# A change to a kernel

A Trainium2 kernel in Tile for eight cores. Each change is traced through the code before it is run; then its result is given, and at the end why.

## The inputs

From the reference program:

~~~python
D_MODEL = 1024
BATCH = 1
SEQ = 1024
DEPTH = 2
DEC_BATCH = 1
DEC_SEQ = 512
PAST_LEN = 128
N_META = 16
HEAD_DIM = 64
BLOCK = 128
WINDOW = 128
ROPE_THETA = 10000.0
EPS = 1e-6
NEG_INF = -1e30
A_WIDTH = D_MODEL // 2
A_HEADS = A_WIDTH // HEAD_DIM
A_KV_HEADS = A_HEADS // 4
A_GROUP = A_HEADS // A_KV_HEADS
B_WIDTH = D_MODEL - A_WIDTH
B_VDIM = 2 * HEAD_DIM
B_HEADS = B_WIDTH // B_VDIM
MIX_WIDTH = A_WIDTH + B_WIDTH
A_Q = A_HEADS * HEAD_DIM
A_KV = A_KV_HEADS * HEAD_DIM
B_QK = 2 * B_HEADS * HEAD_DIM
IN_SIZES = (A_Q, A_KV, A_KV, A_WIDTH, B_QK, B_QK, B_WIDTH, B_WIDTH)
IN_WIDTH = A_Q + 2 * A_KV + A_WIDTH + 2 * B_QK + 2 * B_WIDTH
kernel_name = 'hymba_style_window_gqa_diff_attn_encoder'
_drawn_inputs = setup_float32
def setup_float32(seed: int = 0) -> dict:
    key = jax.random.key(0)
    ks = jax.random.split(key, 14)
    f32 = jnp.float32
    return {
        'x_prompt': jax.random.normal(ks[0], (BATCH, SEQ, D_MODEL), f32),
        'x_sample': jax.random.normal(ks[1], (DEC_BATCH, DEC_SEQ, D_MODEL), f32),
        'meta_tokens': jax.random.normal(ks[2], (N_META, D_MODEL), f32),
        'w_in': jax.random.normal(ks[3], (DEPTH, D_MODEL, IN_WIDTH), f32) * D_MODEL ** -0.5,
        'w_out': jax.random.normal(ks[4], (DEPTH, MIX_WIDTH, D_MODEL), f32) * MIX_WIDTH ** -0.5,
        'pre_norm_g': 1.0 + 0.02 * jax.random.normal(ks[5], (DEPTH, D_MODEL), f32),
        'post_norm_g': 1.0 + 0.02 * jax.random.normal(ks[6], (DEPTH, D_MODEL), f32),
        'sink_logits': 0.5 * jax.random.normal(ks[7], (DEPTH, A_HEADS), f32),
        'lambda_q1': 0.1 * jax.random.normal(ks[8], (DEPTH, HEAD_DIM), f32),
        'lambda_k1': 0.1 * jax.random.normal(ks[9], (DEPTH, HEAD_DIM), f32),
        'lambda_q2': 0.1 * jax.random.normal(ks[10], (DEPTH, HEAD_DIM), f32),
        'lambda_k2': 0.1 * jax.random.normal(ks[11], (DEPTH, HEAD_DIM), f32),
        'subln_g': 1.0 + 0.02 * jax.random.normal(ks[12], (DEPTH, B_VDIM), f32),
    }
def setup_float32(seed=0):
    import zlib
    import numpy as np
    out = dict(_drawn_inputs(seed))
    spreads = {}
    factors = {}
    for name, (base, spread) in spreads.items():
        noise = np.random.default_rng([zlib.crc32(name.encode()), seed]).standard_normal(out[name].shape)
        drawn = base * np.exp(spread * noise) if base else spread * noise
        out[name] = __import__('jax').numpy.asarray(drawn.astype(out[name].dtype))
    for name, factor in factors.items():
        out[name] = (out[name] * factor).astype(out[name].dtype)
    return out
def setup_inputs():
    return {k: jnp.asarray(v).astype(jnp.bfloat16) for k, v in setup_float32(0).items()}
~~~

## The kernel

This version passes the check below. Parts that the changes do not touch are left out, as marked.

~~~python
import math
from contextlib import ExitStack
import numpy as np
import ml_dtypes
import concourse.bass as bass
from concourse import mybir
from concourse.libnrt import PhysicalAddress, get_dma_mask_from_physical, logical_to_physical_core_id
F32 = mybir.dt.float32
BF = mybir.dt.bfloat16
ALU = mybir.AluOpType
ACTF = mybir.ActivationFunctionType
AX = mybir.AxisListType
# ... lines 13 to 63 left out
def emit(tc, ins, outs, tabs, safe, flag):
    tab_d, cst_d, mm_d = tabs
    nc = tc.nc
    V, A, P, G = nc.vector, nc.scalar, nc.tensor, nc.gpsimd
# ... lines 68 to 75 left out
    with tc.sbuf_pool(name="const", bufs=1) as cp, \
# ... lines 77 to 84 left out
        def misc(name, dt=F32):
            return pp.tile([128, 512 if dt == F32 else 1024], dt, name=name, tag="misc", bufs=1)
        A.preload_act_table_set(LOADSETS)
        with tc.manual_schedule():
            ends = {}
            def open_gather():
                ends["P"] = wp.tile([128, 8, 1024], BF, name="ea", tag="w_aq")
                ends["S"] = wp.tile([64, 8, 1024], BF, name="eb", tag="w_ag") if safe else wp.tile([128, 4, 1024], BF, name="eb", tag="w_bk")
# ... lines 93 to 119 left out
            def count():
                okb = ap.tile([128, 8], BF, name="okb")
                V.tensor_copy(okb[:], oka[:, :, 0])
                pf = misc("pflag")
# ... lines 124 to 206 left out
            epst = cp.tile([128, 2], F32, name="epst")
            V.memset(epst[:, 0:1], EPS)
            V.memset(epst[:, 1:2], 1.0)
# ... lines 210 to 213 left out
            def vectors(r0, r1):
                pv = misc(f"pvec{r0}", BF)
# ... lines 216 to 239 left out
            PAs = {s: ap.tile([128, FS[s] // 16 if s == "P" else 4, 3, 128], BF, name=f"PA{s}") for s in "PS"}
# ... lines 241 to 246 left out
            for s, x, n in (("S", xb, 68), ("P", xa, 128)):
# ... lines 248 to 254 left out
                A.activation(sq[s][:], ptv, ACTF.Square)
                V.tensor_tensor(hT[s][:], ptv, g_b, ALU.mult)
                V.tensor_copy(xT[s][:], ptv)
            def rsqrt(out, in_, n, nparts=128, tmp=None):
                t = out if tmp is None else tmp
                A.activation(t, in_, ACTF.Ln, bias=epst[0:nparts, 0:1], scale=1.0 / n)
                A.activation(out, t, ACTF.Exp, scale=-0.5)
# ... lines 262 to 266 left out
            def small_vectors():
# ... lines 268 to 274 left out
                A.activation(lsum[:], lsum[:], ACTF.Exp)
# ... lines 276 to 279 left out
            rstd, cs, rtk, ys = {}, {}, {}, {}
            def layer(l, tail=None):
                if tail:
                    oP, g1, ogA, owner_diff0, owner_TB0 = tail
                def prenorm(s, l=l):
                    F = FS[s]
                    pss = misc(f"pss{s}{l}")
# ... lines 287 to 306 left out
                def rope(src, n, outf, s, name):
                    F = FS[s]
                    raw = dp.tile([128, 4, F], BF, name=name + "raw", tag="raw" + s)
                    A.activation(raw[:, 0:src.shape[1], :], src, ACTF.Copy)
# ... lines 311 to 321 left out
                if True:
# ... lines 323 to 329 left out
                    done = {}
                    def stage_kv(s):
                        t = proj(big(f"pkv{s}{l}")[:, 0, :], W["kv", l], 2 if s == "S" else 1, s)
                        F = FS[s]
                        def out_ak(t1, t2, raw):
                            akc = dp.tile([128, F], BF, name=f"akc{s}{l}", tag=f"akc{s}", bufs=1)
                            V.tensor_tensor(akc[:], t1[:, 0, :], t2[:, 0, :], ALU.add)
                            V.tensor_copy(sndk[s][0:64, 0:4, :], akc[0:64, :].unsqueeze(1).to_broadcast([64, 4, F]))
                            V.tensor_copy(sndk[s][0:64, 4:8, :], akc[64:128, :].unsqueeze(1).to_broadcast([64, 4, F]))
                            if s == "S":
                                avc = dp.tile([128, F], BF, name=f"avc{l}", tag="avc", bufs=1)
                                V.tensor_tensor(avc[:], raw[:, 1, :], rstd[s], ALU.mult)
                                V.tensor_copy(sav[:, 0:4, :], avc[0:64, :].unsqueeze(1).to_broadcast([64, 4, F]))
                                V.tensor_copy(sav[:, 4:8, :], avc[64:128, :].unsqueeze(1).to_broadcast([64, 4, F]))
                                a2a(rav[:], sav[:])
                        return rope(t, 1, out_ak, s, f"ak{s}{l}")
                    def stage_bk(s):
                        t = proj(big(f"pbk{s}{l}")[:, 0, :], W["bk", l], 4, s)
                        def out_bk(t1, t2, raw):
                            V.tensor_tensor(sndk[s][64:128, 0::2, :], t1[0:64], t2[0:64], ALU.add)
                            done["k", s] = V.tensor_tensor(sndk[s][64:128, 1::2, :], t1[64:128], t2[64:128], ALU.add)
                            a2a(K[s][:], sndk[s][:])
                        return rope(t, 4, out_bk, s, f"bk{s}{l}")
                    def stage_q(s, h):
                        nm = "aq" if h == 0 else "bq"
                        t = proj(big(f"pq{h}{s}{l}")[:, 0, :], W[nm, l], 4, s)
                        def out_q(t1, t2, raw):
                            for e in range(2):
                                r = slice(64 * e, 64 * e + 64)
                                done["q" + str(h), s] = V.tensor_tensor(sndq[s][64 * h:64 * h + 64, e::2, :], t1[r], t2[r], ALU.add)
                            r = slice(64 * h, 64 * h + 64)
                            a2a(Q["AB"[h], s][r], sndq[s][r])
                        return rope(t, 4, out_q, s, f"q{h}{s}{l}")
                    def stage_v(s):
                        t = big(f"pv{s}{l}")
                        F = FS[s]
                        if s == "S":
                            tv = proj(t[:, 0, :], W["bv", l], 4, s)
                        else:
                            for k in range(8):
                                P.matmul(t[:, 1, 0:128], hT[s][:, k, :], W["kv", l][:, k, 128:256], start=(k == 0), stop=(k == 7))
                            for k in range(8):
                                P.matmul(t[:, 0, :], hT[s][:, k, :], W["bv", l][:, k, :], start=(k == 0), stop=(k == 7))
                        def fin():
                            if s == "S":
                                V.tensor_tensor(sbv[:, 0::2, :], tv, rstd[s].unsqueeze(1).to_broadcast([128, 4, F]), ALU.mult)
                                done["v", s] = V.tensor_copy(sbv[:, 1::2, :], sbv[:, 0::2, :])
                                a2a(rbv[:], sbv[:])
                                return
                            sv = sndv[:].rearrange("p (a b) f -> p a b f", b=4)
                            avt = t[:, 1, 0:128].rearrange("p (a d) -> p a d", d=64).unsqueeze(2).to_broadcast([128, 2, 4, 64])
                            A.activation(sv[:, :, :, 129:193], avt, ACTF.Copy, scale=rtk[s])
                            bvt = t[:, 0, :].rearrange("p (a d) -> p a d", d=128)
                            A.activation(sndv[:, 0::2, 0:128], bvt, ACTF.Copy, scale=rtk[s])
                            done["v", s] = V.tensor_copy(sndv[:, 1::2, 0:128], sndv[:, 0::2, 0:128])
                            a2a(rvP[:], sndv[:])
                        return fin
                    gate = {}
                    def gate_mm(s, h, pool):
                        F = FS[s]
                        box = []
                        def piece(k0, n):
                            if not box:
                                box.append(pool(f"pg{h}{s}{l}"))
                                if h == 0:
                                    gate[s] = dp.tile([128, 8, F], BF, name=f"gate{s}{l}", tag=f"gate{s}", bufs=1)
                            w = W["ag" if h == 0 else "bg", l]
                            for k in range(k0, k0 + n):
                                for i in range(4):
                                    P.matmul(box[0][:, i * F:(i + 1) * F], w[:, k, 128 * i:128 * i + 128], hT[s][:, k, :],
                                             start=(k == 0 and i == 0), stop=(k == 7), skip_group_check=True)
                        n = 2 if s == "P" else 4
                        return [lambda k0=k0: piece(k0, n) for k0 in range(0, 8, n)], box
                    def gate_fin(s, h, box):
                        F = FS[s]
                        z = dp.tile([128, 4, F], BF, name=f"z{s}{l}{h}", tag="z" + s)
                        e = dp.tile([128, 4, F], F32, name=f"e{s}{l}{h}", tag="e" + s, bufs=2 if s == "S" else 1)
                        sg = dp.tile([128, 4, F], BF, name=f"sg{s}{l}{h}", tag="sg" + s)
                        def f0():
                            t = box[0][:, 0:4 * F].rearrange("p (i t) -> p i t", t=F)
# ... lines 410 to 419 stand in the diff
                            V.tensor_tensor(gate[s][:, 4 * h:4 * h + 4, :], sg[:], z[:], ALU.mult)
                        return [f0, f1, f2, f3]
                    def gate_steps(s, h, pool=misc):
                        mm, box = gate_mm(s, h, pool)
                        fin = []
                        def f(i):
                            if not fin:
                                fin.extend(gate_fin(s, h, box))
                            fin[i]()
                        return mm + [lambda i=i: f(i) for i in range(4)]
                    Kx = ap.tile([128, 640], BF, name=f"Kx{l}", tag="Kx")
                    rvx = ap.tile([128, 640], BF, name=f"rvx{l}", tag="rvx")
                    rax = ap.tile([64, 640], BF, name=f"rax{l}", tag="rax")
                    def unpack(dst, src, n):
                        V.tensor_copy(dst[:, 0:512].rearrange("p (r t) -> p r t", t=64), src[0:n, :, 0:64])
                        V.tensor_copy(dst[:, 512:640].rearrange("p (r t) -> p r t", t=16), src[0:n, :, 52:68])
                    def unpack_S():
                        unpack(Kx, K["S"], 128)
                        unpack(rax, rav, 64)
                        unpack(rvx, rbv, 128)
                    def operands_S():
                        for j0, n in ((0, 4), (4, 1)):
                            pt = acc(f"pvt{l}{j0}", BF)
                            ptv = pt[:].rearrange("p (c t) -> p c t", t=256)
                            for i in range(n):
                                c = slice(128 * (j0 + i), 128 * (j0 + i) + 128)
                                P.transpose(ptv[:, i, 0:128], rvx[:, c], ident)
                                P.transpose(ptv[:, i, 128:192], rax[:, c], ident[0:64, 0:64])
                            if j0 == 0:
                                A.activation(VBs[:, 0:4, 0:128], ptv[:, :, 0:128], ACTF.Copy)
                                V.tensor_copy(VAs[:, 0:4, 0:64], ptv[:, :, 128:192])
                            else:
                                for i in range(2):
                                    V.tensor_scalar(VBs[:, 4 + i, 0:128], ptv[:, 0, 0:128], vm[:, i:i + 1], None, ALU.mult)
                                    V.tensor_scalar(VAs[:, 4 + i, 0:64], ptv[:, 0, 128:192], vm[:, i:i + 1], None, ALU.mult)
                    NB = {"P": 8, "S": 4}
                    def ksrc(s, j):
                        if j == NB[s]:
                            return Kx[:, 512:640]
                        return K["P"][:, j, :] if s == "P" else Kx[:, 128 * j:128 * j + 128]
                    def vsrc(h, s, j):
                        t = VAs if h == "A" else VBs
                        if j == NB[s]:
                            return t[:, 4 + (s == "S"), :]
                        if s == "S":
                            return t[:, j, :]
                        return rvP[:, j, 129:194] if h == "A" else rvP[:, j, 0:129]
                    def qsrc(h, s, b0, b1):
                        q = Q[h, s]
                        return q[:, b0:b1, :] if s == "P" else q[:, 2 * b0:2 * b1, 0:64]
                    rls = RL[:, l, :]
                    so = {}
                    def put(s, half, dst0, dst1, src, rl, n):
                        d = src.shape[-1]
                        rlb = rl.unsqueeze(2).to_broadcast([128, n, d])
                        t = so[half, s]
                        def mul(o, a, b):
                            if half == "A":
                                return V.tensor_tensor(o, a, b, ALU.mult)
                            return V.scalar_tensor_tensor(o, a, mulB[0:a.shape[0], l:l + 1], b, ALU.mult, ALU.mult)
                        if s == "P":
                            m = mul(t[:, dst0:dst1, :], src, rlb)
                        else:
                            mul(t[:, 2 * dst0:2 * dst1:2, :], src[0:64], rlb[0:64])
                            m = V.scalar_tensor_tensor(t[:, 2 * dst0 + 1:2 * dst1:2, :], src[64:128], mulB[64:128, l:l + 1], rlb[64:128], ALU.mult, ALU.mult) \
                                if half == "B" else mul(t[:, 2 * dst0 + 1:2 * dst1:2, :], src[64:128], rlb[64:128])
                        done["o" + half, s] = m
                    def send_o(s, half):
                        dst = (ra if half == "A" else rb)[s]
                        return a2a(dst[0:128 if s == "P" else 64], so[half, s][:])
                    esq, MB = {}, {}
                    def masked(t, h, s, j):
                        nb = NB[s]
                        if h == "A" and j < nb:
                            b0, b1 = max(j - 1, 0), min(j + 2, nb)
                            d0 = b0 - (j - 1)
                            tw = t[:, 0, 0:384].rearrange("p (d t) -> p d t", t=128)
                            P.matmul(tw[:, 0::2, :], ident, masks, start=True, stop=False, skip_group_check=True)
                            P.matmul(tw[:, d0:d0 + b1 - b0, :], ksrc(s, j), qsrc("A", s, b0, b1), start=False, stop=True, skip_group_check=True)
                            return tw[:, d0:d0 + b1 - b0, :], b0, b1
# ... lines 500 to 507 left out
                    def maxima(h, s):
# ... lines 509 to 526 left out
                        if h == "A":
                            esq[s] = dp.tile([128, 8], F32, name=f"esq{s}{l}", tag="esq")
                            A.activation(esq[s][:, 0:nb], mb[:, 0:nb], ACTF.Exp, scale=-SC, bias=sinkf[:, l:l + 1])
# ... lines 530 to 532 left out
                    def steps_A(s):
                        nb = NB[s]
                        ro = 0 if s == "P" else 8
                        so["A", s] = dp.tile([128 if s == "P" else 64, 8, 64], BF, name=f"soA{s}{l}", tag=f"soA{s}", bufs=1)
# ... lines 537 to 548 left out
                        def scores(j0):
# ... lines 550 to 561 left out
                            A.activation(PA[:, j0:j0 + 2].rearrange("p j d t -> p j (d t)"), t[:, :, 0:384], ACTF.Exp, scale=SC)
# ... lines 563 to 566 left out
                        def scores_m():
# ... lines 568 to 575 left out
                            A.activation(PAm[:], t[:, 0:ng, :].rearrange("p a t -> p (a t)"), ACTF.Exp, scale=SC)
# ... lines 577 to 590 left out
                    def steps_B(s):
# ... lines 592 to 596 left out
                        def scores(j):
# ... lines 598 to 608 left out
                            A.activation(pb[:, 0:nb * 128], t[:, 0:nb // 4, :].rearrange("p a t -> p (a t)"), ACTF.Exp, scale=SC)
                            pbs[j] = pb
                        def outputs(j):
# ... lines 612 to 626 left out
                            if j == nb and s == "P":
                                rlm = dp.tile([128, 8], F32, name=f"rlm{l}", tag="rlm")
                                V.tensor_scalar(rlm[:], rls[:, ro:ro + 8], mulB[:, l:l + 1], None, ALU.mult)
                                for i in range(3):
                                    A.activation(so["B", s][:, 3 + i, :], accs[1][:, 129 * i:129 * i + 128], ACTF.Copy, scale=rlm[:, 3 + i:4 + i])
# ... lines 632 to 645 left out
                    def step_metas():
                        groups = []
                        esm = es if not safe else dp.tile([16, 4], F32, name="esm", tag="esm")
                        def safe_scores():
# ... lines 650 to 653 left out
                            for p in range(2):
                                ms = misc(f"ms{p}")
# ... lines 656 to 676 left out
                                if p == 0:
# ... lines 678 to 686 left out
                                    A.activation(esm[:], mbm[:], ACTF.Exp, scale=-SC, bias=sinkf[0:16, l:l + 1])
                            A.activation(PQ[:, 0:288], ms[:, 0:288], ACTF.Exp, scale=SC)
                        def scores():
                            if safe:
                                return safe_scores()
                            ms = misc("ms")
# ... lines 693 to 703 left out
                            A.activation(PQ[:, 0:288], ms[:, 0:288], ACTF.Exp, scale=SC)
# ... lines 705 to 751 left out
                    def owner_TA(s):
                        n = 128
                        og[s] = dp.tile([128, 8, FS[s]], BF, name=f"og{s}{l}", tag=f"og{s}", bufs=1)
                        pt = misc(f"pta{s}{l}", BF)
# ... lines 756 to 760 left out
                    def owner_TB(s):
                        n = 128
                        pt = misc(f"ptb{s}{l}", BF)
                        ptv = pt[:].rearrange("p (c t) -> p c t", t=128)
                        for c in range(4):
                            P.transpose(ptv[:, c, 0:n], ow[s][0:n, c, :], ident[0:n, 0:n])
                        return lambda: V.tensor_tensor(og[s][:, 4:8, 0:n], ptv[:, 0:4, 0:n], gate[s][:, 4:8, 0:n], ALU.mult)
                    def owner_T(s):
                        n = FS[s] if (l == 0 or s == "P") else 64
                        og[s] = dp.tile([128, 8, FS[s]], BF, name=f"og{s}{l}", tag=f"og{s}", bufs=1)
                        pt = misc(f"pt{s}{l}", BF)
# ... lines 772 to 780 left out
                    class Out:
# ... lines 782 to 793 left out
                        def half(self, b, k0):
                            F = self.F
                            if k0 == 0:
                                self.bank = misc(f"po{self.s}{self.l}{b}")[:, 0:4 * F].rearrange("p (c t) -> p c t", t=F)
# ... lines 798 to 803 left out
                        def square(self, b, t):
                            A.activation(self.sq[:, 4 * b:4 * b + 4, :], t, ACTF.Square)
# ... lines 806 to 816 left out
                        def total(self):
                            s, l, F = self.s, self.l, self.F
                            pso = misc(f"pso{s}{l}")
# ... lines 820 to 825 left out
                        def part(self, i):
# ... lines 827 to 834 left out
                            if l == 0:
                                A.activation(sq[s][:, c, :], x1[:, c, :], ACTF.Square)
                                V.tensor_tensor(hT[s][:, c, :], x1[:, c, :], vecb[:, 8 + c.start:8 + c.stop].unsqueeze(2).to_broadcast([128, 4, F]), ALU.mult)
                        def fin(self):
# ... lines 839 to 844 left out
                            for c in h:
                                V.tensor_tensor(x1[:, c, 0:F], self.pog[:, c, :], xo[:, c, 0:F], ALU.add)
                                A.activation(sq[s][:, c, :], x1[:, c, :], ACTF.Square)
# ... lines 848 to 850 left out
                    def to_tokens(dst, s, pool=acc):
                        n = 128 if s == "P" else 64
                        pt = pool("x1t" + s, BF)
                        for c in range(8):
                            P.transpose(pt[0:n, 128 * c:128 * c + 128], xT[s][:, c, 0:n], ident)
                        return lambda: V.tensor_copy(dst[:], pt[0:n, :])
                    def out1():
                        wo = W["out", 1]
                        ys["P"] = ap.tile([128, 1024], BF, name="yP")
                        t = [acc(f"py{h}") for h in range(2)]
                        def mms(h, k0):
                            for k in range(k0, k0 + 4):
                                P.matmul(t[h][:], og["P"][:, k, :], wo[:, k, 512 * h:512 * h + 512], start=(k == 0), stop=(k == 7))
                        mms(0, 0), mms(1, 0)
                        return lambda: out1b(t, mms)
                    def out1b(t, mms):
                        mms(0, 4)
                        mms(1, 4)
                        yss = dp.tile([128, 2], F32, name="yss", tag="yss")
                        jk = dp.tile([128, 1024], BF, name="jkP", tag="pb", bufs=3)
                        yn = dp.tile([128, 1024], BF, name="ynP", tag="yn", bufs=1)
                        for h in range(2):
                            A.activation(jk[:, 512 * h:512 * h + 512], t[h][:], ACTF.Square, accum_out=yss[:, h:h + 1])
                        V.tensor_tensor(yn[:, 0:512], t[0][:], pgb[:, 0:512], ALU.mult)
                        V.tensor_tensor(yss[:, 0:1], yss[:, 0:1], yss[:, 1:2], ALU.add)
                        rsqrt(yss[:, 0:1], yss[:, 0:1], 1024)
                        V.tensor_tensor(yn[:, 512:1024], t[1][:], pgb[:, 512:1024], ALU.mult)
                        def half(h):
                            c = slice(512 * h, 512 * h + 512)
                            V.scalar_tensor_tensor(ys["P"][:, c], yn[:, c], yss[:, 0:1], x1s["P"][:, c], ALU.mult, ALU.add)
                        return half
                    def run(items):
                        pend = []
                        for it in list(items) + [None] * 3:
                            new = [it() if it else None]
                            pend = [f for f in [g() for g in pend] + new if callable(f)]
                    def k_(f, *a):
                        return lambda: f(*a)
                    def with_loads(f, args, key, *loads):
                        def go():
                            g = f(*args)
                            def h():
                                r = g()
                                for nm in loads:
                                    for d in (load_wout(l) if nm == "out" else load_w(l, nm)):
                                        after(d, done[key])
                                return r
                            return h
                        return go
                    attn = steps_A("S") + steps_B("S")
                    if l == 0:
                        prenorm("S"), prenorm("P")
                        def opS():
                            operands_S()
                            A.activation(es[:], sinkt[:], ACTF.Exp)
                        last = []
                        def q1S():
                            unpack_S()
                            return stage_q("S", 1)
                        run([k_(stage_kv, "S"), k_(stage_kv, "P"), k_(stage_bk, "S"), k_(stage_bk, "P"),
                             k_(stage_q, "S", 0), k_(stage_q, "P", 0), with_loads(stage_v, ("S",), ("v", "S"), "ag"), k_(stage_v, "P"),
                             q1S, lambda: last.append(with_loads(stage_q, ("P", 1), ("q1", "P"), "bg", "out")()), small_vectors, opS])
                        def loads1():
                            for nm in ("kv", "bk", "aq", "bv"):
                                after(load_w(1, nm)[0], done["oA", "P"])
                        attn += step_metas() + steps_A("P") + steps_B("P")
                        extra, gp = {}, {}
                        def put_at(i, *fs):
                            for j, f in enumerate(fs):
                                extra.setdefault(i + j, []).append(f)
                        def at(k, f):
                            def go():
                                gp[k] = f()
                            return go
                        put_at(0, last[0])
                        put_at(5, *gate_steps("S", 0))
                        gP0 = gate_steps("P", 0)
                        put_at(0, *gP0[0:5])
                        put_at(12, *gate_steps("S", 1))
                        put_at(16, loads1)
                        dS = diff_steps("S")
                        put_at(14, *dS)
# ... lines 933 to 942 stand in the diff
                        g1 = gate_fin("P", 1, box)
                        ogA = owner_TA("P")
                        after(load_w(1, "bq")[0], done["oB", "P"])
                        stack.close()
                        opened.append(open_collective(1))
                        oP = Out("P")
                        return oP, g1, ogA, owner_diff, owner_TB
                    else:
                        g1[0]()
                        d = owner_diff0("P")
# ... lines 953 to 960 stand in the diff
                        fq0 = stage_q("S", 0)
                        g1[2]()
                        fbk()
                        oP.mm(0, 4)
                        g1[3]()
                        ogB = owner_TB0("P")
                        ogB()
                        fv = stage_v("S")
                        fq0()
                        oP.mm(4, 8)
                        after(load_w(1, "bg")[0], done["k", "S"])
                        fv()
                        oP.squares()
                        fq1 = stage_q("S", 1)
                        oP.scaled()
                        sg0, sg1 = gate_steps("S", 0, acc), gate_steps("S", 1, acc)
                        oP.total()
                        sg0[0](), sg0[1]()
                        oP.fin()
                        sg1[0](), sg1[1]()
                        fq1()
                        for d in load_wout(1):
                            after(d, done["q1", "S"])
                        prenorm("P")
                        fkv, fbk = stage_kv("P"), stage_bk("P")
                        unpack_S()
                        sg0[2](), sg1[2]()
                        fkv()
                        operands_S()
                        fbk()
                        sg0[3](), sg1[3](), sg0[4](), sg1[4]()
                        sg0[5](), sg1[5]()
                        x1s["P"] = ap.tile([128, 1024], BF, name="x1P", tag="xa")
                        attn += steps_A("P") + steps_B("P")
                        extra, gp = {}, {}
                        def put_at(i, *fs):
                            for j, f in enumerate(fs):
                                extra.setdefault(i + j, []).append(f)
                        def at(k, f):
                            def go():
                                gp[k] = f()
                            return go
                        put_at(0, at("q0", k_(stage_q, "P", 0)))
                        put_at(1, lambda: gp["q0"](), at("v", k_(stage_v, "P")))
                        put_at(2, lambda: gp["v"]())
                        extra[2].insert(0, at("q1", k_(stage_q, "P", 1)))
                        put_at(3, lambda: gp["q1"]())
                        gP0 = gate_steps("P", 0)
                        put_at(3, *gP0[0:5])
                        put_at(11, at("x", lambda: to_tokens(x1s["P"], "P", misc)), lambda: gp["x"]())
                        dS = diff_steps("S")
                        put_at(15, lambda: (dS[0](), dS[1]()), *dS[2:])
# ... lines 1013 to 1018 stand in the diff
                        eb, ea = ends["S"], ends["P"]
# ... lines 1020 to 1027 stand in the diff
                        g1 = gate_fin("P", 1, box)
                        g1[0]()
                        pyA = out1()
# ... lines 1031 to 1046 stand in the diff
                            c = slice(512 * i, 512 * i + 512)
                            gather(cc, 2 * i, ys["P"][:, c], lambda r: ea[:, r, c], ea[:, :, c], outs[0][0].rearrange("(r p) d -> p r d", p=128)[:, :, c])
                        if not safe:
                            check(cc)
                            count()
            layer(1, layer(0))
            stack.close()
~~~

## The check

Each version is built for the chip and then run in the instruction-level simulator with its race detector on. The run must end, and the outputs must be finite and agree with the reference within bounds. A version can fail by a data race, a semaphore race, a deadlock, NaN or inf, wrong values, a read of memory that it has not written, or a refusal by the build. The simulator fills memory that was never written with NaN and refuses most reads of bytes that still belong to an earlier tile. Tile gives a tile its slot at its first write; tiles of one tag take their slots in the order in which the code first writes them, while other ready work may be reordered; a deadlock over slots is found when the kernel is built.

## Change 1, to the kernel above

~~~diff
--- before.py
+++ after.py
@@ -410,10 +410,10 @@
                             V.tensor_tensor(z[:], t, rstd[s].unsqueeze(1).to_broadcast([128, 4, F]), ALU.mult)
                             V.tensor_scalar(e[:], z[:], -40.0, None, ALU.max)
                             A.activation(e[:], e[:], ACTF.Exp, scale=-1.0)
+                        def f1():
+                            A.activation(e[:], e[:], ACTF.Ln, bias=epst[:, 1:2])
                             if h == 1:
                                 V.tensor_scalar(z[:], z[:], sublns[:, l:l + 1], None, ALU.mult)
-                        def f1():
-                            A.activation(e[:], e[:], ACTF.Ln, bias=epst[:, 1:2])
                         def f2():
                             A.activation(sg[:], e[:], ACTF.Exp, scale=-1.0)
                         def f3():
@@ -933,10 +933,9 @@
                         put_at(17, at("T", k_(owner_T, "S")), lambda: (gp["T"](), gp.update(o=Out("S").steps())))
                         for i, st in enumerate((18, 18, 19, 19, 20, 21, 22)):
                             put_at(st, lambda i=i: gp["o"][i]())
+                        put_at(18, *gP0[5:])
                         pipeline(attn, extra)
                         prenorm("S", 1)
-                        for f in gP0[5:]:
-                            f()
                         mm, box = gate_mm("P", 1, lambda nm: big(nm)[:, 0, :])
                         for f in mm:
                             f()
@@ -953,8 +952,8 @@
                         after(load_w(1, "ag")[0], ogA())
                         d[0]()
                         fkv = stage_kv("S")
+                        fbk = stage_bk("S")
                         d[1]()
-                        fbk = stage_bk("S")
                         d[2]()
                         g1[1]()
                         fkv()
@@ -1013,6 +1012,7 @@
                         put_at(18, at("T", k_(owner_T, "S")), lambda: (gp["T"](), gp.update(o=Out("S").steps())))
                         for i, st in enumerate((19, 19, 20, 20, 21)):
                             put_at(st, lambda i=i: gp["o"][i]())
+                        put_at(19, *gP0[5:])
                         pipeline(attn, extra)
                         stack.close()
                         cc = open_gather()
@@ -1020,8 +1020,6 @@
                         ogA = owner_TA("P")
                         mm, box = gate_mm("P", 1, lambda nm: big(nm)[:, 0, :])
                         for f in mm:
-                            f()
-                        for f in gP0[5:]:
                             f()
                         ogA()
                         gp["o"][5](), gp["o"][6]()
@@ -1031,16 +1029,19 @@
                         ys["S"] = ap.tile([64, 1024], BF, name="yS", tag="xb")
                         tokS = to_tokens(ys["S"], "S", misc)
                         d = owner_diff("P")
+                        d[0]()
                         g1[1]()
-                        d[0](), d[1]()
+                        d[1]()
+                        g1[2]()
+                        d[2]()
+                        g1[3]()
+                        ogB = owner_TB("P")
+                        ogB()
                         tokS()
-                        d[2]()
-                        g1[2](), g1[3]()
                         if safe:
                             gather(cc, 1, ys["S"][:], None, eb[:], outs[1][0].rearrange("(r p) d -> p r d", p=64))
                         else:
                             gather(cc, 1, ys["S"][:], lambda r: eb[64 * (r % 2):64 * (r % 2) + 64, r // 2, :], eb[:], outs[1][0].rearrange("(a q) d -> q a d", q=128))
-                        owner_TB("P")()
                         half = pyA()
                         for i in range(2):
                             half(i)
~~~

### Trace

1. The diff, hunk by hunk.
 - Hunk 1 (`gate_fin`): the `h == 1` scaling of `z` by `sublns` moves from `f0` to `f1`, after the `Ln`. It touches the SBUF tile `z`, tag "zP" or "zS".
 - Hunk 2 (layer 0): `gP0[5:]` leaves the code after `prenorm("S", 1)` and enters the pipeline through `put_at(18, *gP0[5:])`. It touches `e`, `sg` and `gate["P"][:, 0:4]`.
 - Hunk 3 (start of layer 1): `stage_bk("S")` is called before `d[1]()`. It touches a `big` PSUM tile and the rope scratch.
 - Hunk 4 (layer 1): `put_at(19, *gP0[5:])`.
 - Hunk 5: the old loop over `gP0[5:]` after the pipeline is removed.
 - Hunk 6 (tail): `d`, `g1`, `owner_TB("P")` and `tokS()` are reordered. It touches the PSUM tag "misc", `og["P"]`, `ys["S"]` and `gate["P"]`.

2. Hunk 1. Could `f3` read `z` before it is scaled? `f3` holds `V.tensor_tensor(gate[s][:, 4 * h:4 * h + 4, :], sg[:], z[:], ALU.mult)`, and every printed caller runs f0, f1, f2, f3 in that order. For the S gates n = 4, so there are two matmul pieces, and `sg1[2]` to `sg1[5]` are f0 to f3. For the P gate `g1[0]` to `g1[3]` appear in order. The clamp into `e` reads the unscaled `z` in `f0` as before, so the sigmoid argument is unchanged. `sublns[:, l:l + 1]` keeps its closure value of `l`, including when layer 0's `g1` runs inside layer 1. The operand is the same [128,1] scalar as before. This closes.

3. Hunks 2, 4 and 5. For P, n = 2, which gives four matmul pieces at `gP0[0:4]`, f0 at `gP0[4]`, and f1, f2, f3 at `gP0[5:8]`. In layer 0 the first five stand at steps 0 to 4 and the rest at 18, 19 and 20. In layer 1 they stand at 3 to 7 and at 19, 20 and 21. `put_at` appends each with `extra.setdefault(i + j, [])`, and the passing code already uses step 22 in layer 0 and step 21 in layer 1, so those indices are reached. Do f1 to f3 take PSUM? They read and write only `e`, `sg`, `z` and `gate`. Tag "eP" has one buffer for P, and its next P user is `gate_fin("P", 1, box)`, created after the pipeline in both layers; its first write follows all of `gP0`.

4. Is the earlier write of `gate["P"][:, 0:4]` safe for its reader? The printed reader of that half belongs to the owner path, `ogA` from `owner_TA("P")`, which comes after the pipeline in both layers. The tile is allocated at the first piece, with tag "gateP" and one buffer, well before step 18. `Ln` and `Exp` are already mixed in `rsqrt`, so no new activation function enters. These hunks close.

5. Hunk 3. Before, the order was `stage_kv("S")`, `d[1]()`, `stage_bk("S")`, `d[2]()`; now `stage_bk("S")` comes one call earlier. Both projections were already open together before `fkv()`, so the number of live `big` tiles is unchanged at that point. Does `d[1]` hold PSUM that `stage_bk` needs? The body of `owner_diff` is left out, so no fault can be taken from it. Weights `W["bk", l]` and `hT["S"]` do not depend on the `d` steps in any printed line.

6. Hunk 6, facts. `misc` is `pp.tile([128, 512 if dt == F32 else 1024], dt, name=name, tag="misc", bufs=1)`, so all misc tiles share a single slot of 2 KiB per partition. The line `tokS = to_tokens(ys["S"], "S", misc)` calls `pt = pool("x1t" + s, BF)` and at once issues eight transposes into `pt[0:n, 128 * c:128 * c + 128]`, c = 0 to 7. The slot is therefore held by "x1tS". The only reader is the returned lambda, `V.tensor_copy(dst[:], pt[0:n, :])`, issued when `tokS()` runs.

7. The same place, the second misc tile. `owner_TB("P")` does `pt = misc(f"ptb{s}{l}", BF)` and issues four transposes into it, c = 0 to 3. Its lambda is a VectorE multiply that reads `ptv[:, 0:4, 0:n]`. Before the change the order was: x1tS transposes, `tokS()`, the gather, then `owner_TB("P")()`. The one slot was freed by `tokS()` before ptb was first written.

8. After the change the order is: x1tS transposes; `d[0]`, `g1[1]`, `d[1]`, `g1[2]`, `d[2]`, `g1[3]`; `ogB = owner_TB("P")`; `ogB()`; `tokS()`. Does the slot come free before ptb's first write? By hand:
 - TensorE, ptb transpose c = 0: needs the misc slot, so needs the release of x1tS, so needs the `tokS` copy to finish.
 - VectorE, `ogB` multiply: needs the four ptb transposes.
 - VectorE, `tokS` copy: stands after the `ogB` multiply.
 The Trainium skill's PSUM page states that the VectorE queue is strict FIFO, so the copy cannot pass the multiply once both are queued. The chain is ptb transpose, `tokS` copy, `ogB` multiply, ptb transpose: a closed cycle.

9. Could something break the cycle? A second buffer would, but `bufs=1` is written in `misc`. A different pool for x1tS would, since `to_tokens` defaults to `acc`, but this call passes `misc` explicitly. A reorder that lifts the `tokS` copy ahead of the multiply would, since the copy is ready early; but the body stands under `with tc.manual_schedule():`, whose name and the hand-interleaved code indicate that the written order is kept. The copy and the multiply are both named on `V`, so they do not fall on different engines. The other adjacent misc pairs respect the rule: at layer 1 steps 11 and 12 the x1tP transposes and their copy occupy neighbouring steps, and at the layer 1 start `owner_TB0("P")` is followed at once by `ogB()`.

10. Rest of the tail. `ogB` now follows `g1[3]`, which writes `gate["P"][:, 4:8]`, and `d[2]`, so its other inputs are ready; `half = pyA()` still comes after `ogB()`. The gather of `ys["S"]` still follows `tokS()`. No wrong data arises here.

11. Weighing. Hunks 1 to 5 close on printed lines, apart from the unprinted body of `owner_diff`. The reordered tail leaves two misc tiles live over one slot, with the first tile's reader queued behind the second tile's reader on one engine. In written order this stops on every run, and it should already be found while the kernel is built. The only doubt is whether the scheduler may lift the ready copy. The forecast is a deadlock over the misc slot.

Verdict before the run: it deadlocks (chance of passing: 6 in 100).

### Result

The version deadlocked.

~~~text
concourse.bass_interp.DeadlockException: Deadlock detected!
Tile ptbP1_2576 (needed by I-2577, InstMatmult from kernel.py::766) is waiting for a slot of tag 'misc' of pool 'ps' (bufs=1); all of that tag's slots are held by x1tS_2552.
If the tiles on a line above must be live at the same time, raise bufs= for their tag or give some of them another tag.
Core 0, ins I-2578, InstMatmult from kernel.py::766 deadlocked waiting for instruction I-2577, InstMatmult from kernel.py::766 to start in instruction I-2578
Core 0, ins I-2579, InstMatmult from kernel.py::766 deadlocked waiting for instruction I-2577, InstMatmult from kernel.py::766 to start in instruction I-2579
Core 0, ins I-2581, InstTensorTensor from kernel.py::767 deadlocked waiting for instruction I-2578, InstMatmult from kernel.py::766 to complete in instruction I-2581
Core 0, ins I-2581, InstTensorTensor from kernel.py::767 deadlocked waiting for instruction I-2580, InstMatmult from kernel.py::766 to complete in instruction I-2581
Core 0, ins I-2581, InstTensorTensor from kernel.py::767 deadlocked waiting for instruction I-2579, Inst
~~~

## Trying a fix

Step 8 of the trace found this fault: `ptbP1_2576`, first written by I-2577, waits for the one 'misc' slot held by `x1tS_2552`, and I-2581 is the `ogB` multiply standing before the `tokS` copy. The copy has to be written before `owner_TB("P")`.

~~~diff
--- before.py
+++ after.py
@@ -1036,7 +1036,7 @@
                         d[2]()
                         g1[3]()
+                        tokS()
                         ogB = owner_TB("P")
                         ogB()
-                        tokS()
                         if safe:
                             gather(cc, 1, ys["S"][:], None, eb[:], outs[1][0].rearrange("(r p) d -> p r d", p=64))
~~~

The copy now releases x1tS before the first ptb transpose, so the single misc slot passes on in written order. The three `d` steps and `g1[3]` already lay between x1tS and ptbP1 in the failing order, and the message names none of their tiles as waiting. The gather still follows the copy. No tile or byte is added. What remains is a later fault that the deadlock hid, likely in the left-out bodies, and that weighs little. Chance of passing: 93 in 100.

The patched version passed the check.

The run confirms that writing `tokS()` before `owner_TB("P")` ends the deadlock; the patched version was not run on a chip. The patch cures the fault: x1tS is released before ptb is first written. It gives up only the late place of `tokS()` behind `ogB()`; the gather stays behind `ogB()`. Another place to mend may be the pool passed to `to_tokens`, as step 9 notes; `out1()` has by then taken two tiles from `acc`, whose buffer count is not printed. The change's other hunks passed together, and none is proven alone.

## Why change 1 failed

The rule is that a tile's last read must not stand in its engine's order behind an instruction that waits, directly or through others, for the next tile of the same one-buffer tag. It comes from `tag="misc", bufs=1` in `misc`: the slot passes on only after the old tile's last reader. That the copy stands behind the multiply is read from the code. In the earlier passing kernel `tokS()` was written before `owner_TB("P")()`, which protected the same two tiles.

On a chip. The build stops while the instructions are being ordered, so no program exists and nothing reaches a chip.

The trace in hindsight. The forecast before the run of the change was right. Step 8 decided it, and the message confirms the slot, the holder and the waiting tile. Step 11 left open whether the scheduler might lift the copy over the multiply; the deadlock settles that it did not. Step 9 took from the name `manual_schedule` that written order is kept, which was a guess and held here. Step 5 rested on the left-out body of `owner_diff`, and step 4 on owner code partly left out: it speaks of a printed reader of `gate["P"][:, 0:4]`, but the body of `owner_TA` that would hold that read is not printed; the patched version keeps those other edits, so no fault in them was found by that run. Step 3 is inexact where it says that f1 to f3 read and write only `e`, `sg`, `z` and `gate`: f1 also reads `epst[:, 1:2]` and, for h == 1, `sublns`. Neither read allocates a new PSUM tile, so for the gates at hand its finding that they take no PSUM slot stands.

To carry over. When a reorder under manual scheduling moves a tile's first write ahead of the last read of another tile in the same one-buffer tag, check whether that last read is queued on its engine behind any instruction that waits, directly or through others, for the new tile.
